# A change to a kernel

A Trainium2 kernel in Tile. Each change is traced through the code before it is run; then its result is given, and at the end why.

## The inputs

From the reference program:

~~~python
D_MODEL = 1024
BATCH = 1
SEQ = 2048
DEPTH = 1
HEAD_DIM = 64
N_Q_HEADS = 8
N_KV_HEADS = 2
Q_PER_KV = N_Q_HEADS // N_KV_HEADS
ATTN_WIDTH = N_Q_HEADS * HEAD_DIM
KV_WIDTH = N_KV_HEADS * HEAD_DIM
WINDOW = 128
ATTN_BLOCK = 128
ROPE_THETA = 10000.0
SSM_HEADS = 8
SSM_HEAD_DIM = 64
SSM_WIDTH = SSM_HEADS * SSM_HEAD_DIM
SSM_GROUPS = 2
HEADS_PER_GROUP = SSM_HEADS // SSM_GROUPS
D_STATE = 128
CONV_WIDTH = 4
CHUNK = 128
CONV_CH = SSM_WIDTH + 2 * SSM_GROUPS * D_STATE
MIX_WIDTH = ATTN_WIDTH + SSM_WIDTH
IN_PROJ = ATTN_WIDTH + 2 * KV_WIDTH + SSM_WIDTH + CONV_CH + SSM_HEADS
D_FF = -(-8 * D_MODEL // (3 * 256)) * 256
N_MOD = 6
EPS = 1e-6
kernel_name = "hymba_swa_sink_ssd_adaln_layer"
~~~

The reference program's inputs, by name, type and shape:

~~~text
x: float32 [1, 2048, 1024]
c: float32 [1, 1024]
positions: int32 [1, 2048]
w_ada: float32 [1, 1024, 6144]
b_ada: float32 [1, 6144]
norm1_w: float32 [1, 1024]
w_in: float32 [1, 1024, 2312]
conv_w: float32 [1, 4, 1024]
conv_b: float32 [1, 1024]
dt_bias: float32 [1, 8]
a_log: float32 [1, 8]
d_skip: float32 [1, 8]
attn_sinks: float32 [1, 8]
ssm_norm_w: float32 [1, 512]
w_out: float32 [1, 1024, 1024]
norm2_w: float32 [1, 1024]
w_gate_up: float32 [1, 1024, 5632]
w_down: float32 [1, 2816, 1024]
final_norm_w: float32 [1024]
~~~

## The kernel

This version passes the check below. Parts that the changes do not touch are left out, as marked.

~~~python
import math
from contextlib import ExitStack
import numpy as np
import concourse.bass as bass
import concourse.tile as tile
from concourse import mybir
from concourse.masks import make_identity
from concourse._compat import with_exitstack
F32 = mybir.dt.float32
F32R = mybir.dt.float32r
I32 = mybir.dt.int32
AF = mybir.ActivationFunctionType
ALU = mybir.AluOpType
P = 128
S = 2048
D = 1024
KT = D // P
T = 512
NB = S // T
NT = T // P
FF = 2816
NF = FF // P
G = 4
EPS = 1e-6
NEG = -1e30
RAW, SPLIT = 5, 6
TMP, M1, M2, M4 = 9, 3, 8, 4
RATIO, RATIO_UP = 1.6, 0.55
HALF = 32
ROPE_THETA = 10000.0
# ... lines 31 to 33 left out
PI_IN = float(np.nextafter(np.float32(math.pi), np.float32(0)))
ROUND = 1.5 * 2.0 ** 23
@with_exitstack
def hymba_layer(ctx, tc, xT, crow, pos, wada, vecs, rows, wq, wkv, wz, wx, wo, wgu, wd4, wd2, outT):
    nc = tc.nc
    cst = ctx.enter_context(tc.tile_pool(name="cst", bufs=1))
    wt = ctx.enter_context(tc.tile_pool(name="wt", bufs=1))
    fw = ctx.enter_context(tc.tile_pool(name="fw", bufs=1))
    mixing, projecting = ExitStack(), ExitStack()
    sb = mixing.enter_context(tc.tile_pool(name="mix", bufs=1, side="right"))
    ip = projecting.enter_context(tc.tile_pool(name="inp", bufs=1))
    pp = ctx.enter_context(tc.tile_pool(name="pp", bufs=1, space=bass.MemoryType.PSUM))
    dr = ctx.enter_context(tc.tile_pool(name="dr", bufs=1, space=bass.MemoryType.DRAM))
    def big(tag, bufs, dt=F32, pool=sb):
        return pool.tile([P, T], dt, name=tag, tag=tag, bufs=bufs)
    def pair(tag, bufs, dt=F32R, pool=sb):
        two = pool.tile([P, 2, T], dt, name=tag, tag=tag, bufs=bufs)
        return two[:, 0, :], two[:, 1, :]
    def bank(tag, bufs):
        return pp.tile([P, T], F32, name=tag, tag=tag, bufs=bufs)
    def dense():
        return bank("d", 4)
    def side_bank(i):
        return bank(("am", "at", "sm", "st")[i], 1)
    def tmp():
        return big("t", TMP, pool=fw)
    def m2(dt=F32):
        return big("m2", M2, dt)
    def m4():
        return sb.tile([P, 2, T], F32R, name="m4", tag="m4", bufs=M4)
    def m1():
        return small([P, 2 * P], "m1", M1)
    def norm_bank():
        return dense()
    def small(shape, name, bufs=2, dt=F32, pool=sb):
        return pool.tile(shape, dt, name=name, tag=name, bufs=bufs)
    def const(shape, name, dt=F32, pool=sb):
        return pool.tile(shape, dt, name=name, tag=name, bufs=1)
    vec = const([P, 116], "vec", pool=cst)
    nc.sync.dma_start(vec, vecs)
    row = const([P, 32], "row")
    nc.sync.dma_start(row, rows.broadcast_to([P, 32]))
    posi = const([P, S // P], "posi", I32, pool=ip)
    nc.sync.dma_start(posi, pos)
    csil = small([P, D], "csil", 1, pool=ip)
    nc.sync.dma_start(csil, crow.broadcast_to([P, D]))
    b_ada, n1w, n2w, fw_ = vec[:, 0:48], vec[:, 48:56], vec[:, 56:64], vec[:, 64:72]
    conv_w = vec[:, 72:104].rearrange("p (c i) -> p c i", i=4)
    conv_b, snw = vec[:, 104:112], vec[:, 112:116]
    dt_bias, a_log, d_skip, sinks = (row[:, i * 8:(i + 1) * 8] for i in range(4))
    ident = const([P, P], "ident", pool=cst)
    make_identity(nc, ident)
    ones = const([P, P], "ones", pool=cst)
    nc.gpsimd.memset(ones, 1.0)
    upper = const([P, P], "upper")
    nc.gpsimd.affine_select(out=upper, in_=ones, pattern=[[1, P]], compare_op=ALU.is_ge, fill=0.0,
                            base=0, channel_multiplier=-1)
    later_f = big("it", 3, pool=ip)[:, 0:P]
    nc.gpsimd.affine_select(out=later_f, in_=ones, pattern=[[-1, P]], compare_op=ALU.is_ge, fill=0.0,
                            base=-1, channel_multiplier=1)
# ... lines 94 to 100 left out
    nc.gpsimd.affine_select(out=amask[:, P:2 * P], in_=amask[:, P:2 * P], pattern=[[-1, P]],
                            compare_op=ALU.is_ge, fill=NEG, base=0, channel_multiplier=1)
    halo = const([P, 8, 3], "halo", pool=ip)
    nc.gpsimd.memset(halo, 0.0)
    invf = const([P, HALF], "invf", pool=ip)
    freqs = np.float32(ROPE_THETA) ** (-np.arange(HALF, dtype=np.float32) / np.float32(HALF))
    for j in range(HALF):
        nc.gpsimd.memset(invf[:, j:j + 1], float(freqs[j]))
    for i in range(2):
        cs, th = csil[:, i * T:(i + 1) * T], big("it", 3, pool=ip)
        nc.scalar.activation(th, cs, AF.Tanh, scale=0.5)
        nc.vector.scalar_tensor_tensor(cs, th, 1.0, cs, ALU.add, ALU.mult)
    mod = const([P, 48], "mod", pool=cst)
    def ada(i, tag, bufs, pool=sb):
        w = pool.tile([P, 2, T], F32, name=tag, tag=tag, bufs=bufs).rearrange("p h t -> p (h t)")
        load = nc.sync.dma_start(w, wada[i])
        dot = nc.vector.tensor_tensor_reduce(w, w, csil, 0.5, b_ada[:, i:i + 1], ALU.mult, ALU.add, mod[:, i:i + 1])
        return load, dot
    dsh = const([P, 4], "dsh", pool=cst)
    scl1 = const([P, 8], "scl1", pool=ip)
    scl2 = const([P, 8], "scl2", pool=cst)
    sh1, gate1, sh2, gate2 = (mod[:, i * 8:(i + 1) * 8] for i in (0, 2, 3, 5))
    cos = const([P, S // P, HALF], "cos", pool=ip)
    sin = const([P, S // P, HALF], "sin", pool=ip)
    def rope_tables():
        posf = const([P, S // P], "posf", pool=ip)
        nc.vector.tensor_copy(posf, posi)
        ang = big("it", 3, pool=ip)
        ang3 = ang.rearrange("p (t j) -> p t j", j=HALF)
        nc.vector.tensor_tensor(ang3, posf.unsqueeze(2).broadcast_to([P, S // P, HALF]),
                                invf.unsqueeze(1).broadcast_to([P, S // P, HALF]), ALU.mult)
        for dst, turn in ((sin, 0.0), (cos, 0.25)):
            k, r = big("it", 3, pool=ip), big("it", 3, pool=ip)
            nc.vector.tensor_scalar(k, ang, 1.0 / (2 * math.pi), turn, ALU.mult, ALU.add)
            nc.vector.tensor_scalar(k, k, ROUND, None, ALU.add)
            nc.vector.tensor_scalar(k, k, ROUND, turn, ALU.subtract, ALU.subtract)
            nc.vector.scalar_tensor_tensor(r, k, -TWO_PI_1, ang, ALU.mult, ALU.add)
            nc.vector.scalar_tensor_tensor(r, k, -TWO_PI_2, r, ALU.mult, ALU.add)
            nc.vector.scalar_tensor_tensor(r, k, -TWO_PI_3, r, ALU.mult, ALU.add)
            nc.vector.tensor_scalar(r, r, PI_IN, -PI_IN, ALU.min, ALU.max)
            nc.scalar.activation(dst.rearrange("p t j -> p (t j)"), r, AF.Sin)
    def rsqrt(y, ms, n, eng=nc.vector):
        scr = small([P, 3, 8], "rsq", 1, pool=cst)
        a, b, xh = (scr[:, i, :n] for i in range(3))
        nc.vector.tensor_scalar(a.bitcast(I32), ms.bitcast(I32), 1, None, ALU.logical_shift_right)
        nc.vector.tensor_scalar(y.bitcast(I32), a.bitcast(I32), -1.0, float(0x5F3759DF), ALU.mult, ALU.add)
        if eng is nc.gpsimd:
            eng.tensor_scalar(xh, ms, -0.5, 0.0, ALU.mult, ALU.add)
            for _ in range(3):
                eng.tensor_tensor(a, y, y, ALU.mult)
                eng.tensor_tensor(b, a, xh, ALU.mult)
                eng.tensor_scalar(a, b, 1.0, 1.5, ALU.mult, ALU.add)
                eng.tensor_tensor(y, a, y, ALU.mult)
            return
        for _ in range(3):
            nc.vector.tensor_tensor(a, y, y, ALU.mult)
            nc.vector.scalar_tensor_tensor(b, a, -0.5, ms, ALU.mult, ALU.mult)
            nc.vector.scalar_tensor_tensor(y, b, 1.5, y, ALU.add, ALU.mult)
# ... lines 159 to 161 left out
        split.last = nc.vector.tensor_tensor(lo, x, hi.bitcast(F32), ALU.subtract)
        return hi, lo
    turn = [0]
    def weight(src, n=T, share=False):
        raw = wt.tile([P, 528], F32, name="raw", tag="raw", bufs=RAW)
        two = wt.tile([P, 2, 528], F32R, name="w", tag="w", bufs=SPLIT)
        hi, lo = two[:, 0, :n], two[:, 1, :n]
        nc.sync.dma_start(raw[:, :n], src)
        nc.scalar.activation(hi, raw[:, :n], AF.Copy)
        turn[0] += share
        eng = nc.vector if share and turn[0] % 3 == 0 else nc.gpsimd
        eng.tensor_tensor(lo, raw[:, :n], hi.bitcast(F32), ALU.subtract)
        return hi, lo
    def mm3(out, ahi, alo, bhi, blo, first, last):
        nc.tensor.matmul(out, ahi, bhi, start=first, stop=False)
        nc.tensor.matmul(out, ahi, blo, start=False, stop=False)
        nc.tensor.matmul(out, alo, bhi, start=False, stop=last)
    def square_into(acc, x, first, eng=nc.gpsimd, tmp=tmp):
        if first:
            nc.scalar.activation(acc, x, AF.Square)
        else:
            sq = tmp()[:, 0:x.shape[1]]
            nc.scalar.activation(sq, x, AF.Square)
            eng.tensor_tensor(acc, acc, sq, ALU.add)
    def rstd(acc, eng=nc.vector, st=None):
        st, n = norm_bank() if st is None else st, acc.shape[1] // P
        for t in range(n):
            nc.tensor.matmul(st[:, 2 * t:2 * t + 2], acc[:, t * P:(t + 1) * P], ones[:, 0:2], start=True, stop=True)
        ms = small([P, NT], "ms", 2, pool=cst)[:, 0:n]
        nc.vector.tensor_scalar(ms, st[:, 0:2 * n].rearrange("p (t k) -> p t k", k=2)[:, :, 0], 1.0 / D, EPS,
                                ALU.mult, ALU.add)
        y = small([P, NT], "rstd", 5, pool=cst)[:, 0:n]
        rsqrt(y, ms, n, eng)
        return y
    def spread(y, eng=nc.vector, bc=None):
        dg, n = tmp(), y.shape[1]
        for t in range(n):
            spread.last = eng.tensor_scalar(dg[:, t * P:(t + 1) * P], ident, y[:, t:t + 1], 0.0, ALU.mult, ALU.add)
        bc = (norm_bank() if bc is None else bc)[:, 0:n * P]
        nc.tensor.matmul(bc, ones, dg[:, 0:n * P], start=True, stop=True)
        return bc
    def modulated(x, bc, scale, shift):
        h = tmp()
        nc.vector.scalar_tensor_tensor(h, x, scale, bc, ALU.mult, ALU.mult)
        hi, lo = pair("hl", 8, pool=ip)
        nc.scalar.activation(hi, h, AF.Identity, bias=shift)
        nc.vector.scalar_tensor_tensor(lo, h, shift, hi.bitcast(F32), ALU.add, ALU.subtract)
        return hi, lo
    def load_x(b, d):
        x = tmp()
        load_x.last = nc.sync.dma_start(x, xT[b, d])
        return x
    def norm1(b, h):
        acc = tmp()
        for d in range(KT):
            square_into(acc, load_x(b, d), d == 0)
        yield
        bc = spread(rstd(acc))
        yield
        for d in range(KT):
            h.append(modulated(load_x(b, d), bc, scl1[:, d:d + 1], sh1[:, d:d + 1]))
    q_d = [dr.tile([P, T], F32, name=f"q{t}") for t in range(S // P)]
    z_d = [dr.tile([P, T], F32, name=f"z{t}") for t in range(S // P)]
    kv_d = [dr.tile([P, 2 * P], F32, name=f"kv{t}") for t in range(S // P)]
    xs_d = [dr.tile([8, P, T], F32, name=f"xs{b}") for b in range(NB)]
    dt_of = {}
    def in_proj(b, h, after_first=None):
        dt_of[b] = small([P, NT, 8], "dt", 3)
        def tokens(srcs, n, toks):
            per = 2 if n == 256 else 1
            banks = [dense() for _ in range(len(toks) // per)]
            plan = [(i, t, banks[i // per][:, i % per * n:i % per * n + n]) for i, t in enumerate(toks)]
            for kp in range(KT // 2):
                whi, wlo = weight(srcs[kp], 2 * n)
                for e in range(2):
                    k, cs = 2 * kp + e, slice(e * n, (e + 1) * n)
                    for i, t, out in plan:
                        ts = slice(t * P, (t + 1) * P)
                        mm3(out, h[k][0][:, ts], h[k][1][:, ts], whi[:, cs], wlo[:, cs],
                            k == 0 and i % per == 0, k == KT - 1 and i % per == per - 1)
            return [(t, out) for _, t, out in plan]
        def tokens_by_k():
            qb = [dense() for _ in range(NT)]
            kvb = [side_bank(i) for i in range(NT)]
            for kp in range(KT // 2):
                with tc.issue_after(ready.ins):
                    ws = [weight(wq[0][kp], 512), weight(wq[1][kp], 512), weight(wkv[kp], 528)]
                for e in range(2):
                    k = 2 * kp + e
                    for t in range(NT):
                        ts = slice(t * P, (t + 1) * P)
                        for c in range(2):
                            cs = slice(e * 256, e * 256 + 256)
                            mm3(qb[t][:, c * 256:c * 256 + 256], h[k][0][:, ts], h[k][1][:, ts],
                                ws[c][0][:, cs], ws[c][1][:, cs], k == 0 and c == 0, k == KT - 1 and c == 1)
                        cs = slice(e * 264, e * 264 + 264)
                        mm3(kvb[t][:, 0:264], h[k][0][:, ts], h[k][1][:, ts], ws[2][0][:, cs], ws[2][1][:, cs],
                            k == 0, k == KT - 1)
            return ([(t, qb[t][:, c * 256:c * 256 + 256]) for c in range(2) for t in range(NT)],
                    [(t, kvb[t]) for t in range(NT)])
        def rope(dst, src, heads, gt):
            s4 = src.rearrange("p (h two j) -> p h two j", two=2, j=HALF)
            d4 = dst.rearrange("p (h two j) -> p h two j", two=2, j=HALF)
            tm = big("it", 3, pool=ip)[:, :heads * 64]
            t4 = tm.rearrange("p (h two j) -> p h two j", two=2, j=HALF)
            c = cos[:, gt, :].unsqueeze(1).broadcast_to([P, heads, HALF])
            s = sin[:, gt, :].unsqueeze(1).broadcast_to([P, heads, HALF])
            for i in range(2):
                nc.vector.tensor_tensor(d4[:, :, i, :], s4[:, :, i, :], c, ALU.mult)
                nc.vector.tensor_tensor(t4[:, :, i, :], s4[:, :, 1 - i, :], s, ALU.mult)
            for i, op in ((0, ALU.subtract), (1, ALU.add)):
                nc.gpsimd.tensor_tensor(d4[:, :, i, :], d4[:, :, i, :], t4[:, :, i, :], op)
        every = range(NT)
        def put_q(part, got):
            for t, ps in got:
                q = small([P, 256], "sq", 2, pool=ip)
                rope(q, ps, 4, b * NT + t)
                nc.sync.dma_start(q_d[b * NT + t][:, part * 256:part * 256 + 256], q)
        def put_kv(got):
            for t, ps in got:
                kv = small([P, 2 * P], "skv", 2, pool=ip)
                rope(kv[:, 0:P], ps[:, 0:P], 2, b * NT + t)
                nc.scalar.copy(kv[:, P:2 * P], ps[:, P:2 * P])
                nc.vector.tensor_tensor(dt_of[b][:, t, :], ps[:, 2 * P:2 * P + 8], dt_bias, ALU.add)
                nc.sync.dma_start(kv_d[b * NT + t], kv)
        def keys_values():
            for half in range(2):
                put_kv(tokens(wkv, 264, (2 * half, 2 * half + 1)))
                yield
        if b == 0:
            got_q, got_kv = tokens_by_k()
            after_first()
            put_q(0, got_q[:4])
            put_q(1, got_q[4:])
            put_kv(got_kv)
            yield
        else:
            for part in range(2):
                put_q(part, tokens(wq[part], 256, every))
                yield
            yield from keys_values()
        for c in range(8):
            ps = dense()
            for half in range(2):
                whi, wlo = weight(wx[c, half])
                for i in range(4):
                    k = 4 * half + i
                    ws = slice(i * P, (i + 1) * P)
                    mm3(ps, whi[:, ws], wlo[:, ws], h[k][0], h[k][1], k == 0, k == KT - 1)
            cin = small([P, T + 3], "cin", 2, pool=ip)
            nc.gpsimd.tensor_copy(cin[:, 0:3], halo[:, c, :])
            nc.scalar.copy(cin[:, 3:T + 3], ps)
# ... lines 314 to 331 left out
    spill = [dr.tile([8, P, T], F32, name=f"mix{b}") for b in range(NB)]
    mid = [dr.tile([8, P, T], F32, name=f"mid{b}") for b in range(NB)]
# ... lines 334 to 341 left out
        scr = m1()
# ... lines 343 to 346 left out
        nc.scalar.activation(u, u, AF.Exp, scale=-1.0)
# ... lines 348 to 359 left out
        alo = small([P, NT, 8], "alo", 1)
        nc.vector.tensor_copy(ahi, a)
        nc.vector.tensor_tensor(alo, a, ahi.bitcast(F32), ALU.subtract)
        ps = bank("st", 1)
# ... lines 364 to 369 left out
    def bc64(v):
        return v.unsqueeze(2).broadcast_to([P, 8, 64])
    def by_head(x):
        return x.rearrange("p (h d) -> p h d", d=64)
    def attentions(b):
        held = []
        def values_of(sms, slots, t):
            got = {}
            def one(j):
                if j == 0:
                    got["out"] = m2()
                if j % 2 == 0:
                    got["pT"] = [m4().rearrange("p h t -> p (h t)").rearrange("p (b j k) -> p b j k", b=4, j=2)
                                 for _ in range(2)]
                transposed(sms[j], got["pT"], len(slots), j % 2)
                if j % 2:
                    values(got["out"], got["pT"], slots, j // 2)
                if j == 3:
                    nc.sync.dma_start(spill[b][0:4, :, t * P:(t + 1) * P].rearrange("c p t -> p c t"),
                                      got["out"].rearrange("p (c t) -> p c t", c=4))
            return [lambda j=j: one(j) for j in range(4)]
        for t in range(NT):
            gt = b * NT + t
            q, kv = m2(), m1()
            nc.sync.dma_start(kv, kv_d[gt])
            nc.sync.dma_start(q, q_d[gt])
            slot = gt % 2
            slots = [slot] if gt == 0 else [1 - slot, slot]
            ps = bank("at", 1)
            nc.tensor.transpose(ps[:, 0:P], kv[:, 0:P], ident)
            for r in range(2):
                rs = slice(r * 64, (r + 1) * 64)
                nc.scalar.copy(k_ring[rs, 0, slot, r, :], ps[rs, 0:P])
                nc.vector.tensor_tensor(k_ring[rs, 1, slot, r, :], ps[rs, 0:P],
                                        k_ring[rs, 0, slot, r, :].bitcast(F32), ALU.subtract)
            ps = bank("at", 1)
            for j in range(4):
                nc.tensor.transpose(ps[:, j * P:(j + 1) * P], q[:, j * P:(j + 1) * P], ident)
            qT = m4()
            qhi, qlo = qT[:, 0, :], qT[:, 1, :]
            nc.scalar.activation(qhi, ps, AF.Copy, scale=0.125)
            nc.vector.scalar_tensor_tensor(qlo, ps, 0.125, qhi.bitcast(F32), ALU.mult, ALU.subtract)
            st = small([P, 4, 8], "ast", 1)
            yield
            sms = []
            for j in range(4):
                if held:
                    held.pop(0)()
                sms.append(scores(st, qhi, qlo, slots, j))
                if j % 2:
                    yield
            load_values(kv, slot)
            probabilities(st, sms, slots)
            held = values_of(sms, slots, t)
            yield
        for last in held:
            last()
        yield
    def load_values(kv, slot):
# ... lines 429 to 432 left out
        nc.gpsimd.tensor_tensor(vlo, v, vhi.bitcast(F32), ALU.subtract)
    def scores(st, qhi, qlo, slots, j):
        mx = st[:, 0, :]
        ns = len(slots)
# ... lines 437 to 439 left out
        for i, slot in enumerate(slots):
# ... lines 441 to 448 left out
        return sm
    def probabilities(st, sms, slots):
        mx, nm, den, es = (st[:, i, :] for i in range(4))
        ns = len(slots)
# ... lines 453 to 464 left out
        ps = bank("at", 1)
# ... lines 466 to 468 left out
        ps = ps[:, :2 * P * ns].rearrange("p (b k) -> p b k", k=P)
# ... lines 470 to 474 left out
        for s, slot in enumerate(slots):
# ... lines 476 to 481 left out
    def ssd(b, sp, t, gt, dst):
        dt, ahi, alo, ex = sp
        ts = slice(t * P, (t + 1) * P)
# ... lines 485 to 489 left out
        ps = bank("st", 1)
# ... lines 491 to 496 left out
        ps = bank("st", 1)
# ... lines 498 to 501 left out
        ps = bank("st", 1)
# ... lines 503 to 508 left out
        ms = []
# ... lines 510 to 543 left out
        st = bank("sm", 1)
# ... lines 545 to 551 left out
        else:
            nc.vector.tensor_copy(new, st)
        carry["state"] = new
        yield
        nc.vector.scalar_tensor_tensor(y, y, 0.5, z, ALU.mult, ALU.mult)
        ss = small([P, 2], "ss", 1)
        o = m2()
        for g in range(2):
            nc.scalar.activation(o[:, g * 256:(g + 1) * 256], y[:, g * 256:(g + 1) * 256], AF.Square, accum_out=ss[:, g:g + 1])
        nc.vector.tensor_scalar(ss, ss, 1.0 / 256, EPS, ALU.mult, ALU.add)
        rs = small([P, 2], "rs", 2)
        rsqrt(rs, ss, 2, nc.gpsimd)
        for g in range(2):
            gs = slice(g * 256, (g + 1) * 256)
            nc.scalar.activation(y[:, gs], y[:, gs], AF.Copy, scale=rs[:, g:g + 1])
        ps = bank("st", 1)
        for c in range(4):
            nc.tensor.transpose(ps[:, c * P:(c + 1) * P], y[:, c * P:(c + 1) * P], ident)
        o3 = o.rearrange("p (c t) -> p c t", c=4)
        for c in range(4):
            nc.scalar.activation(o3[:, c, :], ps[:, c * P:(c + 1) * P], AF.Copy, scale=snw[:, c:c + 1])
        nc.sync.dma_start(dst[4:8, :, ts].rearrange("c p t -> p c t"), o3)
        yield
    def ssds(b):
        sp = steps(b)
        yield
        gens = [ssd(b, sp, t, b * NT + t, spill[b]) for t in range(NT)]
        next(gens[0])
        yield
        for t in range(NT):
            for _ in range(3):
                next(gens[t])
                yield
            if t + 1 < NT:
                next(gens[t + 1])
                yield
            drain(gens[t])
            yield
    def out_proj(b, y_of, pool, bank_of, norm=None):
        mix = []
        for c in range(KT):
            m = tmp()
            nc.sync.dma_start(m, spill[b][c])
            mix.append(split(m, pair("mo", 8, pool=pool)))
            if c % 4 == 3:
                yield
        acc = tmp()
        for c in range(KT):
            ps = bank_of(c)
            for half in range(2):
                whi, wlo = weight(wo[c, half])
                for i in range(4):
                    k = 4 * half + i
                    ws = slice(i * P, (i + 1) * P)
                    mm3(ps, whi[:, ws], wlo[:, ws], mix[k][0], mix[k][1], k == 0, k == KT - 1)
            x = tmp()
            nc.sync.dma_start(x, xT[b, c])
            nc.vector.scalar_tensor_tensor(x, ps, gate1[:, c:c + 1], x, ALU.mult, ALU.add)
            nc.sync.dma_start(mid[b][c], x)
            square_into(acc, x, c == 0)
            yield
        y_of[b] = rstd(acc, st=norm and norm())
        yield
    act_d = [dr.tile([NF, 2, P, T], F32, name=f"act{s}") for s in range(2)]
# ... lines 616 to 618 left out
        eng = nc.vector if flip[0] % 2 else nc.gpsimd
        eng.tensor_tensor(lo, x, hi.bitcast(F32), ALU.subtract)
    def halves(x, eng):
        two = wt.tile([P, 2, 528], F32R, name="w", tag="w", bufs=SPLIT)
        hi, lo = two[:, 0, 0:T], two[:, 1, 0:T]
        nc.scalar.activation(hi, x, AF.Copy)
        eng.tensor_tensor(lo, x, hi.bitcast(F32), ALU.subtract)
        return hi, lo
    def load_w(src):
        raw = wt.tile([P, 528], F32, name="raw", tag="raw", bufs=RAW)[:, 0:T]
        nc.sync.dma_start(raw, src)
        return raw
    def operands(s, ops, bp, banks):
        bc = [spread(y_of[2 * s + j], bc=banks[j]) for j in range(2)]
        for n in ("b11", "b21", "b22", "t1", "t2", "t3", "t4"):
            ops[n] = []
        yield
        for k in range(4):
            h = {}
            for i in range(2):
                for j in range(2):
                    d = k + 4 * i
                    x = tmp()
                    nc.sync.dma_start(x, mid[2 * s + j][d])
                    nc.vector.scalar_tensor_tensor(x, x, scl2[:, d:d + 1], bc[j], ALU.mult, ALU.mult)
                    h[i, j] = x
            sh = [sh2[:, k + 4 * i:k + 4 * i + 1] for i in range(2)]
            for name, i, j in (("b11", 0, 0), ("b21", 1, 0), ("b22", 1, 1)):
                hi, lo = pair("b", 28, pool=bp)
                nc.scalar.activation(hi, h[i, j], AF.Identity, bias=sh[i])
                nc.vector.scalar_tensor_tensor(lo, h[i, j], sh[i], hi.bitcast(F32), ALU.add, ALU.subtract)
                ops[name].append((hi, lo))
            def keep(name, x):
                hi, lo = pair("b", 28, pool=bp)
                nc.scalar.activation(hi, x, AF.Copy)
                nc.gpsimd.tensor_tensor(lo, x, hi.bitcast(F32), ALU.subtract)
                ops[name].append((hi, lo))
            t1, t3 = tmp(), h[0, 1]
            nc.vector.tensor_tensor(t1, h[0, 1], h[0, 0], ALU.subtract)
            keep("t1", t1)
            nc.vector.scalar_tensor_tensor(t3, h[1, 1], dsh[:, k:k + 1], h[0, 1], ALU.add, ALU.subtract)
            keep("t3", t3)
            t2, t4 = h[1, 1], h[1, 0]
            nc.vector.scalar_tensor_tensor(t2, h[0, 0], sh[0], t3, ALU.add, ALU.add)
            keep("t2", t2)
            nc.vector.scalar_tensor_tensor(t4, h[1, 0], sh[1], t2, ALU.add, ALU.subtract)
            keep("t4", t4)
            yield
    def product(out, a, b, first):
        for k in range(4):
            ks = slice(k * P, (k + 1) * P)
            ahi, alo = a[0][:, ks], a[1][:, ks]
            bhi, blo = b[k]
            nc.tensor.matmul(out, ahi, bhi, start=first and k == 0, stop=False, skip_group_check=True)
            nc.tensor.matmul(out, ahi, blo, start=False, stop=False, skip_group_check=True)
            nc.tensor.matmul(out, alo, bhi, start=False, stop=k == 3, skip_group_check=True)
    def quad(s, f, ops, banks):
        a11, a21, a22, a12 = (load_w(wgu[f, u, half]) for u, half in ((0, 0), (1, 0), (1, 1), (0, 1)))
        w11 = halves(a11, nc.vector)
        s1, s2, s3, s4 = (big("s", 3, pool=fw) for _ in range(4))
        nc.gpsimd.tensor_tensor(s1, a21, a22, ALU.add)
        nc.gpsimd.tensor_tensor(s2, s1, a11, ALU.subtract)
        ws2 = halves(s2, nc.gpsimd)
        ws1 = halves(s1, nc.vector)
        nc.gpsimd.tensor_tensor(s3, a11, a21, ALU.subtract)
        ws3 = halves(s3, nc.gpsimd)
        w12 = halves(a12, nc.vector)
        nc.gpsimd.tensor_tensor(s4, a12, s2, ALU.subtract)
        ws4 = halves(s4, nc.gpsimd)
        w22 = halves(a22, nc.vector)
        pa, pb, pc, pd = banks
        u2, u3, c22 = tmp(), tmp(), tmp()
        product(pa, w11, ops["b11"], True)
        nc.scalar.activation(u2, pa, AF.Copy)
        yield
        product(pb, ws2, ops["t2"], True)
        nc.vector.tensor_tensor(u2, u2, pb, ALU.add)
        yield
        product(pc, ws1, ops["t1"], True)
        nc.scalar.activation(c22, pc, AF.Copy)
        yield
        product(pd, ws3, ops["t3"], True)
        nc.vector.tensor_tensor(u3, u2, pd, ALU.add)
        nc.gpsimd.tensor_tensor(c22, c22, u3, ALU.add)
        yield
        product(pa, w12, ops["b21"], False)
        g1, g2, c12 = tmp(), tmp(), tmp()
        nc.scalar.activation(g1, pa, AF.Tanh, scale=0.5)
        nc.vector.scalar_tensor_tensor(g1, g1, 1.0, pa, ALU.add, ALU.mult)
        yield
        product(pc, ws4, ops["b22"], False)
        nc.vector.tensor_tensor(c12, u2, pc, ALU.add)
        nc.scalar.activation(g2, c12, AF.Tanh, scale=0.5)
        nc.vector.scalar_tensor_tensor(g2, g2, 1.0, c12, ALU.add, ALU.mult)
        nc.gpsimd.tensor_tensor(g2, g2, c22, ALU.mult)
        nc.sync.dma_start(act_d[s][f, 1], g2)
        yield
        product(pd, w22, ops["t4"], False)
        nc.vector.tensor_tensor(u2, u2, pd, ALU.add)
        nc.vector.tensor_tensor(g1, g1, u2, ALU.mult)
        nc.sync.dma_start(act_d[s][f, 0], g1)
        yield
    def down(b, dn):
        x2 = [big("x2", 8, pool=dn) for _ in range(KT)]
        for c in range(KT):
            nc.sync.dma_start(x2[c], mid[b][c])
        for g in range(6):
            n = G if g < 5 else NF - 5 * G
            act = []
            for i in range(n):
                a = tmp()
                nc.sync.dma_start(a, act_d[b // 2][g * G + i, b % 2])
                hi, lo = pair("a", 8, pool=dn)
                nc.scalar.activation(hi, a, AF.Copy)
                lower(lo, a, hi)
                act.append((hi, lo))
            def columns(c, ts, w, at, sq=None):
                ps = dense()[:, ts]
                for i in range(n):
                    wc = slice(at + i * P, at + (i + 1) * P)
                    hi, lo = act[i]
                    mm3(ps, w[0][:, wc], w[1][:, wc], hi[:, ts], lo[:, ts], i == 0, i == n - 1)
                x = x2[c][:, ts]
                nc.vector.scalar_tensor_tensor(x, ps, gate2[:, c:c + 1], x, ALU.mult, ALU.add)
                if sq is not None:
                    square_into(sq[:, ts], x, c == 0, nc.gpsimd, tmp)
            if g < 5:
                for c in range(KT):
                    columns(c, slice(0, T), halves(load_w(wd4[g, c]), nc.gpsimd if c % 2 else nc.vector), 0)
                    yield
            else:
                ws = [halves(load_w(wd2[c]), nc.gpsimd if c % 2 else nc.vector) for c in range(4)]
                parts = 2 if b == NB - 1 else 1
                acc = tmp()
                for part in range(parts):
                    ts = slice(part * T // parts, (part + 1) * T // parts)
                    for c in range(KT):
                        columns(c, ts, ws[c // 2], c % 2 * n * P, acc)
                        yield
                    bc = spread(rstd(acc[:, ts], st=side_bank(2)), bc=side_bank(3))
                    for d in range(KT):
                        x = x2[d][:, ts]
                        nc.vector.scalar_tensor_tensor(x, x, fw_[:, d:d + 1], bc, ALU.mult, ALU.mult)
                        (nc.scalar if b == NB - 1 and d % 2 else nc.sync).dma_start(outT[b, d][:, ts], x)
    def drain(side):
        for _ in side:
            pass
    def first_norm():
        accs, h, x0 = [tmp(), tmp()], [], []
        for d in range(KT):
            if d % 2 == 0:
                x0.extend(pair("mo", 8, F32, pool=ip))
            x = x0[d]
            nc.sync.dma_start(x, xT[0, d])
            square_into(accs[d % 2], x, d < 2, nc.gpsimd if d % 2 else nc.vector)
        acc = accs[0]
        nc.vector.tensor_tensor(acc, acc, accs[1], ALU.add)
        ps = spread(rstd(acc, nc.gpsimd), nc.gpsimd)
        ready = spread.last
        bc = tmp()
        nc.scalar.copy(bc, ps)
        for d in range(KT):
            ada(8 + d, "mo", 8, ip)
            nc.vector.scalar_tensor_tensor(scl1[:, d:d + 1], mod[:, 8 + d:9 + d], 1.0, n1w[:, d:d + 1],
                                           ALU.add, ALU.mult)
            last = ada(d, "mo", 8, ip)
            if d == 3:
                mark = last[1]
            h.append(modulated(x0[d], bc, scl1[:, d:d + 1], sh1[:, d:d + 1]))
        return h, ready, last, mark
    h, ready, (last_load, last_dot), mark = first_norm()
    def after_first():
        with tc.issue_after(mark.ins):
            rope_tables()
    nc.scalar.activation(neg_a, a_log, AF.Exp)
    nc.vector.tensor_scalar(neg_a, neg_a, -1.0, None, ALU.mult)
    nc.vector.tensor_scalar(vec[:, 72:112], vec[:, 72:112], 0.5, None, ALU.mult)
    def rest_of_ada(after_load):
        for i in (*range(16, 24), *range(32, 40), *range(24, 32), *range(40, 48)):
            with tc.issue_after(after_load.ins), tc.issue_after(in_proj.last.ins):
                ada(i, "aw", 1, ip)
            if i == 39:
                nc.vector.scalar_tensor_tensor(scl2, mod[:, 32:40], 1.0, n2w, ALU.add, ALU.mult)
            if i == 31:
                nc.vector.tensor_tensor(dsh, sh2[:, 4:8], sh2[:, 0:4], ALU.subtract)
            yield
        nc.vector.tensor_scalar(gate2, gate2, 0.5, None, ALU.mult)
        yield
    y_of, sides, due, ada_rest = {}, [], [0.0], None
    def beside(main, ratio):
        for i, _ in enumerate(main):
            yield i
            if ada_rest is not None:
                next(ada_rest, None)
            due[0] += ratio
            while due[0] >= 1.0:
                due[0] -= 1.0
                while sides and next(sides[0], sides) is sides:
                    sides.pop(0)
    def finish(last):
        while last in sides:
            if next(sides[0], sides) is sides:
                sides.pop(0)
    def project(b, h):
        for i in beside(in_proj(b, h, after_first), RATIO):
            if i == (0 if b == 0 else 3):
                sides.append(attentions(b))
        sd = ssds(b)
        sides.append(sd)
        return sd
    ssd_of = {}
    for b in range(NB):
        ssd_of[b] = project(b, h)
        if b + 1 < NB:
            h = []
            if b == 0:
# ... lines 835 to 843 left out
    projecting.close()
    def quads(s, ops, banks):
        for f in range(NF):
            yield from quad(s, f, ops, banks(f))
    with tc.tile_pool(name="b0", bufs=1, reuse_waits="tile") as bp:
        ops = {}
        drain(operands(0, ops, bp, [dense(), dense()]))
        drain(beside(quads(0, ops, lambda f: [dense() for _ in range(4)]), RATIO_UP))
        finish(ssd_of[NB - 1])
    mixing.close()
    dn = ctx.enter_context(tc.tile_pool(name="dn", bufs=1, side="right", reuse_waits="tile"))
    with tc.tile_pool(name="op", bufs=1, reuse_waits="tile") as op:
        for b in (2, 3):
            sides.append(out_proj(b, y_of, op, lambda c: side_bank(c % 2), lambda: side_bank(2)))
        last = sides[-1]
        drain(beside(down(0, dn), 0.46))
        finish(last)
    bp = ctx.enter_context(tc.tile_pool(name="b1", bufs=1, reuse_waits="tile"))
    ops = {}
    sides.append(operands(1, ops, bp, [side_bank(0), side_bank(1)]))
    last = sides[-1]
    drain(beside(down(1, dn), 0.2))
    finish(last)
    drain(quads(1, ops, lambda f: [side_bank(i) if f % 2 else dense() for i in range(4)]))
    drain(down(2, dn))
    drain(down(3, dn))
_OUTS = [((1, S, D), "float32")]
def _layout(x, c, positions, w_ada, b_ada, norm1_w, w_in, conv_w, conv_b, dt_bias, a_log, d_skip, attn_sinks,
            ssm_norm_w, w_out, norm2_w, w_gate_up, w_down, final_norm_w):
    a = np.ascontiguousarray
    out = {}
    out["xT"] = a(x[0].T.reshape(KT, P, NB, T).transpose(2, 0, 1, 3))
    out["crow"] = a(c.reshape(1, D))
    out["pos"] = a(positions[0].reshape(S // P, P).T)
    out["wada"] = a(w_ada[0].T.reshape(48, P, D))
    cols = lambda v, n: v.reshape(n, P).T
    cw = conv_w[0].reshape(4, 8, P).transpose(2, 1, 0).reshape(P, 32)
    out["vecs"] = a(np.concatenate([cols(b_ada[0], 48), cols(norm1_w[0], 8), cols(norm2_w[0], 8),
                                    cols(final_norm_w, 8), cw, cols(conv_b[0], 8), cols(ssm_norm_w[0], 4)], axis=1))
    sk = attn_sinks[0].reshape(2, 4).T.reshape(8)
    out["rows"] = a(np.concatenate([dt_bias[0], a_log[0], d_skip[0], sk])[None])
    w = w_in[0]
    q = w[:, 0:512].reshape(D, 2, 4, 64).transpose(0, 2, 1, 3).reshape(D, 512)
    def moving(m, n):
        return m.reshape(4, 2, P, -1, n).transpose(3, 0, 2, 1, 4).reshape(-1, 4, P, 2 * n)
    out["wq"] = a(moving(q, 256))
    out["wkv"] = a(moving(np.concatenate([w[:, 512:768], w[:, 2304:2312]], axis=1), 264)[0])
    out["wz"] = a(moving(w[:, 768:1280], 256))
    def chunks(m, n):
        return m.reshape(2, 4, P, n, P).transpose(3, 0, 2, 1, 4).reshape(n, 2, P, 512)
    out["wx"] = a(chunks(w[:, 1280:2304], 8))
    wo = w_out[0]
# ... lines 896 to 903 left out
def build(nc, arrays):
    args = [nc.dram_tensor(f"in_{n}_dram", v.shape, mybir.dt.from_np(v.dtype), kind="ExternalInput").ap()
            for n, v in arrays.items()]
    out = nc.dram_tensor("out_0_dram", (NB, KT, P, T), F32, kind="ExternalOutput").ap()
# ... lines 908 to 919 left out
~~~

## The check

Each version is built for the chip and then run in the instruction-level simulator with its race detector on. The run must end, and the outputs must be finite and agree with the reference within bounds. A version can fail by a data race, a semaphore race, a deadlock, NaN or inf, wrong values, a read of memory that it has not written, or a refusal by the build. The simulator fills memory that was never written with NaN and refuses most reads of bytes that still belong to an earlier tile. Tile gives a tile its slot at its first write; tiles of one tag take their slots in the order in which the code first writes them, while other ready work may be reordered; a deadlock over slots is found when the kernel is built.

## Change 1, to the kernel above

~~~diff
--- before.py
+++ after.py
@@ -34,7 +34,7 @@
 PI_IN = float(np.nextafter(np.float32(math.pi), np.float32(0)))
 ROUND = 1.5 * 2.0 ** 23
 @with_exitstack
-def hymba_layer(ctx, tc, xT, crow, pos, wada, vecs, rows, wq, wkv, wz, wx, wo, wgu, wd4, wd2, outT):
+def hymba_layer(ctx, tc, xT, pos, wada, vecs, rows, wq, wkv, wz, wx, wo, wgu, wd4, wd2, outT):
     nc = tc.nc
     cst = ctx.enter_context(tc.tile_pool(name="cst", bufs=1))
     wt = ctx.enter_context(tc.tile_pool(name="wt", bufs=1))
@@ -69,17 +69,15 @@
         return pool.tile(shape, dt, name=name, tag=name, bufs=bufs)
     def const(shape, name, dt=F32, pool=sb):
         return pool.tile(shape, dt, name=name, tag=name, bufs=1)
-    vec = const([P, 116], "vec", pool=cst)
+    vec = const([P, 124], "vec", pool=cst)
     nc.sync.dma_start(vec, vecs)
     row = const([P, 32], "row")
     nc.sync.dma_start(row, rows.broadcast_to([P, 32]))
     posi = const([P, S // P], "posi", I32, pool=ip)
     nc.sync.dma_start(posi, pos)
-    csil = small([P, D], "csil", 1, pool=ip)
-    nc.sync.dma_start(csil, crow.broadcast_to([P, D]))
     b_ada, n1w, n2w, fw_ = vec[:, 0:48], vec[:, 48:56], vec[:, 56:64], vec[:, 64:72]
     conv_w = vec[:, 72:104].rearrange("p (c i) -> p c i", i=4)
-    conv_b, snw = vec[:, 104:112], vec[:, 112:116]
+    conv_b, snw, ccol = vec[:, 104:112], vec[:, 112:116], vec[:, 116:124]
     dt_bias, a_log, d_skip, sinks = (row[:, i * 8:(i + 1) * 8] for i in range(4))
     ident = const([P, P], "ident", pool=cst)
     make_identity(nc, ident)
@@ -106,16 +104,18 @@
     freqs = np.float32(ROPE_THETA) ** (-np.arange(HALF, dtype=np.float32) / np.float32(HALF))
     for j in range(HALF):
         nc.gpsimd.memset(invf[:, j:j + 1], float(freqs[j]))
-    for i in range(2):
-        cs, th = csil[:, i * T:(i + 1) * T], big("it", 3, pool=ip)
-        nc.scalar.activation(th, cs, AF.Tanh, scale=0.5)
-        nc.vector.scalar_tensor_tensor(cs, th, 1.0, cs, ALU.add, ALU.mult)
+    csil = const([P, 8, 2], "csil", pool=ip)
+    cth = const([P, 8], "cth", pool=ip)
+    nc.scalar.activation(cth, ccol, AF.Tanh, scale=0.5)
+    nc.vector.scalar_tensor_tensor(cth, cth, 1.0, ccol, ALU.add, ALU.mult)
+    nc.vector.tensor_scalar(csil, cth.unsqueeze(2).broadcast_to([P, 8, 2]), 0.5, None, ALU.mult)
     mod = const([P, 48], "mod", pool=cst)
-    def ada(i, tag, bufs, pool=sb):
-        w = pool.tile([P, 2, T], F32, name=tag, tag=tag, bufs=bufs).rearrange("p h t -> p (h t)")
+    def ada(i, tag, bufs, out):
+        w = ip.tile([P, 2, T], F32, name=tag, tag=tag, bufs=bufs).rearrange("p h t -> p (h t)")
         load = nc.sync.dma_start(w, wada[i])
-        dot = nc.vector.tensor_tensor_reduce(w, w, csil, 0.5, b_ada[:, i:i + 1], ALU.mult, ALU.add, mod[:, i:i + 1])
-        return load, dot
+        for k in range(KT):
+            nc.tensor.matmul(out, w[:, k * P:(k + 1) * P], csil[:, k, :], start=k == 0, stop=k == KT - 1)
+        return load
     dsh = const([P, 4], "dsh", pool=cst)
     scl1 = const([P, 8], "scl1", pool=ip)
     scl2 = const([P, 8], "scl2", pool=cst)
@@ -139,9 +139,9 @@
             nc.vector.scalar_tensor_tensor(r, k, -TWO_PI_3, r, ALU.mult, ALU.add)
             nc.vector.tensor_scalar(r, r, PI_IN, -PI_IN, ALU.min, ALU.max)
             nc.scalar.activation(dst.rearrange("p t j -> p (t j)"), r, AF.Sin)
-    def rsqrt(y, ms, n, eng=nc.vector):
-        scr = small([P, 3, 8], "rsq", 1, pool=cst)
-        a, b, xh = (scr[:, i, :n] for i in range(3))
+    def rsqrt(y, ms, n, eng=nc.vector, tag="rsq", pool=cst):
+        scr = small([P, 3, n], tag, 1, pool=pool)
+        a, b, xh = (scr[:, i, :] for i in range(3))
         nc.vector.tensor_scalar(a.bitcast(I32), ms.bitcast(I32), 1, None, ALU.logical_shift_right)
         nc.vector.tensor_scalar(y.bitcast(I32), a.bitcast(I32), -1.0, float(0x5F3759DF), ALU.mult, ALU.add)
         if eng is nc.gpsimd:
@@ -175,7 +175,7 @@
     def mm3(out, ahi, alo, bhi, blo, first, last):
         nc.tensor.matmul(out, ahi, bhi, start=first, stop=False)
         nc.tensor.matmul(out, ahi, blo, start=False, stop=False)
-        nc.tensor.matmul(out, alo, bhi, start=False, stop=last)
+        mm3.last = nc.tensor.matmul(out, alo, bhi, start=False, stop=last)
     def square_into(acc, x, first, eng=nc.gpsimd, tmp=tmp):
         if first:
             nc.scalar.activation(acc, x, AF.Square)
@@ -187,7 +187,7 @@
         st, n = norm_bank() if st is None else st, acc.shape[1] // P
         for t in range(n):
             nc.tensor.matmul(st[:, 2 * t:2 * t + 2], acc[:, t * P:(t + 1) * P], ones[:, 0:2], start=True, stop=True)
-        ms = small([P, NT], "ms", 2, pool=cst)[:, 0:n]
+        ms = small([P, NT], "ms", 1, pool=cst)[:, 0:n]
         nc.vector.tensor_scalar(ms, st[:, 0:2 * n].rearrange("p (t k) -> p t k", k=2)[:, :, 0], 1.0 / D, EPS,
                                 ALU.mult, ALU.add)
         y = small([P, NT], "rstd", 5, pool=cst)[:, 0:n]
@@ -225,7 +225,7 @@
     kv_d = [dr.tile([P, 2 * P], F32, name=f"kv{t}") for t in range(S // P)]
     xs_d = [dr.tile([8, P, T], F32, name=f"xs{b}") for b in range(NB)]
     dt_of = {}
-    def in_proj(b, h, after_first=None):
+    def in_proj(b, h):
         dt_of[b] = small([P, NT, 8], "dt", 3)
         def tokens(srcs, n, toks):
             per = 2 if n == 256 else 1
@@ -242,10 +242,8 @@
             return [(t, out) for _, t, out in plan]
         def tokens_by_k():
             qb = [dense() for _ in range(NT)]
-            kvb = [side_bank(i) for i in range(NT)]
             for kp in range(KT // 2):
-                with tc.issue_after(ready.ins):
-                    ws = [weight(wq[0][kp], 512), weight(wq[1][kp], 512), weight(wkv[kp], 528)]
+                ws = [weight(wq[c][kp], 512) for c in range(2)]
                 for e in range(2):
                     k = 2 * kp + e
                     for t in range(NT):
@@ -254,11 +252,7 @@
                             cs = slice(e * 256, e * 256 + 256)
                             mm3(qb[t][:, c * 256:c * 256 + 256], h[k][0][:, ts], h[k][1][:, ts],
                                 ws[c][0][:, cs], ws[c][1][:, cs], k == 0 and c == 0, k == KT - 1 and c == 1)
-                        cs = slice(e * 264, e * 264 + 264)
-                        mm3(kvb[t][:, 0:264], h[k][0][:, ts], h[k][1][:, ts], ws[2][0][:, cs], ws[2][1][:, cs],
-                            k == 0, k == KT - 1)
-            return ([(t, qb[t][:, c * 256:c * 256 + 256]) for c in range(2) for t in range(NT)],
-                    [(t, kvb[t]) for t in range(NT)])
+            return qb
         def rope(dst, src, heads, gt):
             s4 = src.rearrange("p (h two j) -> p h two j", two=2, j=HALF)
             d4 = dst.rearrange("p (h two j) -> p h two j", two=2, j=HALF)
@@ -289,17 +283,16 @@
                 put_kv(tokens(wkv, 264, (2 * half, 2 * half + 1)))
                 yield
         if b == 0:
-            got_q, got_kv = tokens_by_k()
-            after_first()
-            put_q(0, got_q[:4])
-            put_q(1, got_q[4:])
-            put_kv(got_kv)
+            for t, ps in enumerate(tokens_by_k()):
+                q = m2()
+                rope(q, ps, 8, t)
+                nc.sync.dma_start(q_d[t], q)
             yield
         else:
             for part in range(2):
                 put_q(part, tokens(wq[part], 256, every))
                 yield
-            yield from keys_values()
+        yield from keys_values()
         for c in range(8):
             ps = dense()
             for half in range(2):
@@ -560,7 +553,7 @@
             nc.scalar.activation(o[:, g * 256:(g + 1) * 256], y[:, g * 256:(g + 1) * 256], AF.Square, accum_out=ss[:, g:g + 1])
         nc.vector.tensor_scalar(ss, ss, 1.0 / 256, EPS, ALU.mult, ALU.add)
         rs = small([P, 2], "rs", 2)
-        rsqrt(rs, ss, 2, nc.gpsimd)
+        rsqrt(rs, ss, 2, nc.gpsimd, "rss", sb)
         for g in range(2):
             gs = slice(g * 256, (g + 1) * 256)
             nc.scalar.activation(y[:, gs], y[:, gs], AF.Copy, scale=rs[:, g:g + 1])
@@ -671,7 +664,7 @@
             bhi, blo = b[k]
             nc.tensor.matmul(out, ahi, bhi, start=first and k == 0, stop=False, skip_group_check=True)
             nc.tensor.matmul(out, ahi, blo, start=False, stop=False, skip_group_check=True)
-            nc.tensor.matmul(out, alo, bhi, start=False, stop=k == 3, skip_group_check=True)
+            mm3.last = nc.tensor.matmul(out, alo, bhi, start=False, stop=k == 3, skip_group_check=True)
     def quad(s, f, ops, banks):
         a11, a21, a22, a12 = (load_w(wgu[f, u, half]) for u, half in ((0, 0), (1, 0), (1, 1), (0, 1)))
         w11 = halves(a11, nc.vector)
@@ -718,9 +711,13 @@
         nc.vector.tensor_tensor(g1, g1, u2, ALU.mult)
         nc.sync.dma_start(act_d[s][f, 0], g1)
         yield
+    finish_of = {}
     def down(b, dn):
-        x2 = [big("x2", 8, pool=dn) for _ in range(KT)]
-        for c in range(KT):
+        x2 = []
+        def residual():
+            c = len(x2)
+            extra = c < 3 and b % 2 == 0
+            x2.append(big("s", 3, pool=fw) if extra else big("x2", 8, pool=dn))
             nc.sync.dma_start(x2[c], mid[b][c])
         for g in range(6):
             n = G if g < 5 else NF - 5 * G
@@ -744,22 +741,38 @@
                     square_into(sq[:, ts], x, c == 0, nc.gpsimd, tmp)
             if g < 5:
                 for c in range(KT):
+                    if g == 0:
+                        residual()
                     columns(c, slice(0, T), halves(load_w(wd4[g, c]), nc.gpsimd if c % 2 else nc.vector), 0)
+                    if g == 0 and c in (0, 2):
+                        norm_of_block_before(b)
                     yield
             else:
                 ws = [halves(load_w(wd2[c]), nc.gpsimd if c % 2 else nc.vector) for c in range(4)]
                 parts = 2 if b == NB - 1 else 1
                 acc = tmp()
+                def final(ts):
+                    y = rstd(acc[:, ts], st=side_bank(2))
+                    yield
+                    bc = spread(y, bc=side_bank(3))
+                    for d in range(KT):
+                        x = x2[d][:, ts]
+                        nc.vector.scalar_tensor_tensor(x, x, fw_[:, d:d + 1], bc, ALU.mult, ALU.mult)
+                        (nc.scalar if b == NB - 1 and d % 2 else nc.sync).dma_start(outT[b, d][:, ts], x)
+                    yield
                 for part in range(parts):
                     ts = slice(part * T // parts, (part + 1) * T // parts)
                     for c in range(KT):
                         columns(c, ts, ws[c // 2], c % 2 * n * P, acc)
                         yield
-                    bc = spread(rstd(acc[:, ts], st=side_bank(2)), bc=side_bank(3))
-                    for d in range(KT):
-                        x = x2[d][:, ts]
-                        nc.vector.scalar_tensor_tensor(x, x, fw_[:, d:d + 1], bc, ALU.mult, ALU.mult)
-                        (nc.scalar if b == NB - 1 and d % 2 else nc.sync).dma_start(outT[b, d][:, ts], x)
+                    if parts > 1:
+                        drain(final(ts))
+                    else:
+                        finish_of[b] = final(ts)
+    def norm_of_block_before(b):
+        if b - 1 in finish_of:
+            with tc.issue_after(mm3.last.ins):
+                next(finish_of[b - 1], None)
     def drain(side):
         for _ in side:
             pass
@@ -773,30 +786,29 @@
             square_into(accs[d % 2], x, d < 2, nc.gpsimd if d % 2 else nc.vector)
         acc = accs[0]
         nc.vector.tensor_tensor(acc, acc, accs[1], ALU.add)
-        ps = spread(rstd(acc, nc.gpsimd), nc.gpsimd)
-        ready = spread.last
-        bc = tmp()
-        nc.scalar.copy(bc, ps)
+        bc = spread(rstd(acc, st=side_bank(0)), bc=side_bank(1))
+        ps = side_bank(3)
+        one = const([P, 8], "one", pool=ip)
+        nc.vector.tensor_scalar(one, b_ada[:, 8:16], 1.0, None, ALU.add)
         for d in range(KT):
-            ada(8 + d, "mo", 8, ip)
-            nc.vector.scalar_tensor_tensor(scl1[:, d:d + 1], mod[:, 8 + d:9 + d], 1.0, n1w[:, d:d + 1],
-                                           ALU.add, ALU.mult)
-            last = ada(d, "mo", 8, ip)
-            if d == 3:
-                mark = last[1]
+            for i in (8 + d, d):
+                load = ada(i, "mo", 8, ps[:, 2 * i:2 * i + 2])
+            nc.vector.scalar_tensor_tensor(scl1[:, d:d + 1], ps[:, 2 * (8 + d):2 * (8 + d) + 1], one[:, d:d + 1],
+                                           n1w[:, d:d + 1], ALU.add, ALU.mult)
+            nc.vector.tensor_tensor(sh1[:, d:d + 1], ps[:, 2 * d:2 * d + 1], b_ada[:, d:d + 1], ALU.add)
             h.append(modulated(x0[d], bc, scl1[:, d:d + 1], sh1[:, d:d + 1]))
-        return h, ready, last, mark
-    h, ready, (last_load, last_dot), mark = first_norm()
-    def after_first():
-        with tc.issue_after(mark.ins):
-            rope_tables()
+        return h, load
+    rope_tables()
+    h, last_load = first_norm()
     nc.scalar.activation(neg_a, a_log, AF.Exp)
     nc.vector.tensor_scalar(neg_a, neg_a, -1.0, None, ALU.mult)
     nc.vector.tensor_scalar(vec[:, 72:112], vec[:, 72:112], 0.5, None, ALU.mult)
     def rest_of_ada(after_load):
         for i in (*range(16, 24), *range(32, 40), *range(24, 32), *range(40, 48)):
-            with tc.issue_after(after_load.ins), tc.issue_after(in_proj.last.ins):
-                ada(i, "aw", 1, ip)
+            ps = dense()[:, 0:2]
+            with tc.issue_after(after_load.ins):
+                ada(i, "aw", 1, ps)
+            nc.vector.tensor_tensor(mod[:, i:i + 1], ps[:, 0:1], b_ada[:, i:i + 1], ALU.add)
             if i == 39:
                 nc.vector.scalar_tensor_tensor(scl2, mod[:, 32:40], 1.0, n2w, ALU.add, ALU.mult)
             if i == 31:
@@ -820,8 +832,8 @@
             if next(sides[0], sides) is sides:
                 sides.pop(0)
     def project(b, h):
-        for i in beside(in_proj(b, h, after_first), RATIO):
-            if i == (0 if b == 0 else 3):
+        for i in beside(in_proj(b, h), RATIO):
+            if i == (2 if b == 0 else 3):
                 sides.append(attentions(b))
         sd = ssds(b)
         sides.append(sd)
@@ -855,16 +867,20 @@
     with tc.tile_pool(name="op", bufs=1, reuse_waits="tile") as op:
         for b in (2, 3):
             sides.append(out_proj(b, y_of, op, lambda c: side_bank(c % 2), lambda: side_bank(2)))
-        last = sides[-1]
-        drain(beside(down(0, dn), 0.46))
-        finish(last)
+        drain(beside(down(0, dn), 0.36))
+        rest = down(1, dn)
+        for _ in beside(rest, 0.8):
+            if not sides:
+                break
     bp = ctx.enter_context(tc.tile_pool(name="b1", bufs=1, reuse_waits="tile"))
     ops = {}
     sides.append(operands(1, ops, bp, [side_bank(0), side_bank(1)]))
     last = sides[-1]
-    drain(beside(down(1, dn), 0.2))
+    drain(beside(rest, 0.25))
     finish(last)
-    drain(quads(1, ops, lambda f: [side_bank(i) if f % 2 else dense() for i in range(4)]))
+    for i, _ in enumerate(quads(1, ops, lambda f: [side_bank(i) if f % 2 else dense() for i in range(4)])):
+        if i in (0, 2):
+            norm_of_block_before(2)
     drain(down(2, dn))
     drain(down(3, dn))
 _OUTS = [((1, S, D), "float32")]
@@ -873,13 +889,13 @@
     a = np.ascontiguousarray
     out = {}
     out["xT"] = a(x[0].T.reshape(KT, P, NB, T).transpose(2, 0, 1, 3))
-    out["crow"] = a(c.reshape(1, D))
     out["pos"] = a(positions[0].reshape(S // P, P).T)
-    out["wada"] = a(w_ada[0].T.reshape(48, P, D))
+    out["wada"] = a(w_ada[0].reshape(8, P, 48, P).transpose(2, 1, 0, 3).reshape(48, P, D))
     cols = lambda v, n: v.reshape(n, P).T
     cw = conv_w[0].reshape(4, 8, P).transpose(2, 1, 0).reshape(P, 32)
     out["vecs"] = a(np.concatenate([cols(b_ada[0], 48), cols(norm1_w[0], 8), cols(norm2_w[0], 8),
-                                    cols(final_norm_w, 8), cw, cols(conv_b[0], 8), cols(ssm_norm_w[0], 4)], axis=1))
+                                    cols(final_norm_w, 8), cw, cols(conv_b[0], 8), cols(ssm_norm_w[0], 4),
+                                    cols(c[0], 8)], axis=1))
     sk = attn_sinks[0].reshape(2, 4).T.reshape(8)
     out["rows"] = a(np.concatenate([dt_bias[0], a_log[0], d_skip[0], sk])[None])
     w = w_in[0]
~~~

### Trace

1. The hunks, in diff order.
   - Signature drops `crow`.
   - `vec` becomes 124 columns, with `ccol = vec[:, 116:124]`.
   - `csil` becomes `[P, 8, 2]`, with a new `cth`.
   - `ada` becomes eight matmuls into a PSUM slice.
   - `rsqrt` takes a tag and a pool; scratch is `[P, 3, n]`.
   - `mm3.last` is recorded, in `product` too.
   - `ms` goes to one buffer.
   - Block 0 of `in_proj` drops the KV side banks, ropes 8 heads into `m2()`, then runs `keys_values()`.
   - The SSD `rsqrt` uses `"rss"` in `sb`.
   - `down` takes some residual tiles from tag `s` and defers its final norm through `finish_of` and `norm_of_block_before`.
   - `first_norm` uses side banks 0, 1 and 3. `rope_tables()` runs earlier.
   - `rest_of_ada` uses a `dense()` bank.
   - Attention for block 0 starts at i == 2.
   - The tail splits `down(1)` in two.
   - `_layout` changes `wada` and `vecs`.

2. Does the matmul form of `ada` compute the same product? `w_ada[0].reshape(8, P, 48, P).transpose(2, 1, 0, 3)` gives [i, p, k, m], so `w[:, k*P:(k+1)*P]` holds rows k·128+p and columns i·128+m. `cols(c[0], 8)` gives c[k·128+p] at [p, k]. `csil` is 0.5·(tanh(c/2)+1)·c, which is silu, in two equal columns. The output at m, summed over p and k, is the modulation; column 0 is read. `scl1` is (ps + (b+1))·n1w and `sh1` is ps + b. Both agree with the old formulas.

3. Are the bytes of `ccol` written and kept? The `vecs` DMA fills all 124 columns: 48+8+8+8+32+8+4+8 = 124. The later halving touches `vec[:, 72:112]` only. The argument list follows `arrays.items()`, where `crow` also disappears; the final call in `build` is left out.

4. Can the sixteen groups in one bank destroy each other? Group i writes columns 2i and 2i+1, up to column 31, with `start=k == 0` and `stop=k == KT - 1`. The next group starts only after the previous one's eighth matmul in PE order. The Trainium skill's PSUM page says that such a start clears the bits of the bank and leaves the data. A finished group has no more additions to make, so its sums survive. DVE reads earlier columns while PE goes on to later ones of the same bank; Tile tracks overlap per bank and serialises the two engines, so no collision follows.

5. Bank and slot use in `first_norm`. `st` is bank am, `bc` is at, `ps` is st; no KV bank is wanted now. `bc` stays in PSUM for eight `modulated` calls, each with `x` in SBUF, so there is one PSUM tensor input. In `scl1`, `ps` is the PSUM tensor, with `one` and `n1w` in SBUF. Tag `mo` has 8 slots: x0 holds four at first, which leaves at least four to the sixteen `ada` tiles, each freed by its matmuls.

6. Moved `rope_tables()`: it needs `posi`, `invf`, `cos` and `sin`, all declared and loaded above it. In tag `it` (3 buffers), `ang`, `k` and `r` are live together; the second turn's `k` and `r` follow the release of the first pair. The earlier `later_f` tile is consumed in left-out lines 94 to 100, before it.

7. Block 0 projections. The four `qb` banks have 512 columns: c == 0 starts the bank, c == 1 finds cleared bits and overwrites its own columns, as coded by `k == 0 and c == 0`. `rope(q, ps, 8, t)` takes 512 columns of `it` and 512 of `m2`; `cos[:, t, :]` broadcasts over 8 heads. The stored order is part 0 then part 1, equal to `put_q`. `keys_values` then takes two dense banks per half. Yields are i = 0 after q, 1 and 2 after the halves, so at i == 2 every `kv_d` write and every `dt_of[0]` column is already traced. Attention reads follow their writes.

8. `rest_of_ada`: is `dense()` starved? Each step takes one bank, matmuls into it, and one DVE add releases it. `tokens` with n = 256 or 264 takes two banks for the shown calls; a convolution channel takes one. `issue_after(after_load.ins)` binds only same-engine loads to an earlier load. The line that starts this generator lies in 835 to 843, left out, so its argument cannot be checked.

9. Scratch. `rsq` with n of 4 or 2 shares one slot sized to the larger; `ms` with one buffer is written, read by `rsqrt` and released before the next `rstd` in trace order. `rss` has two columns for `ss`. Nothing indexes beyond n.

10. Residual slots, by hand.
    - `down(0)`: c = 0..2 take all three `s` tiles (the `quads(0)` users are done), c = 3..7 take five of eight `x2`.
    - `down(1)`: c = 0, 1, 2 take the last three. After column 0 the first `next` runs `rstd` for block 0; after column 2 the second scales and stores all eight tiles.
    - Residual 3 is traced after that, and its slot comes from block 0's x2[3]. So the wait points to earlier work.
    - `down(2)` takes three `s` and five `x2`; block 1's eight were finished at i = 0 and 2 of `quads(1)`.
    - `down(3)` takes three free `x2`, then block 2's, after c == 2. Block 3 runs its two parts at once through `drain(final(ts))`.

11. Could `issue_after(mm3.last.ins)` close a cycle? `mm3.last` is always the newest traced matmul, so edges go from later PE work to earlier work. At c == 2 that matmul needs residual 2 only later, in DVE, and no slot held by block 0's final. Exhausted generators are met with `next(..., None)`, as when `down(2)` calls for block 1 again.

12. Does deferred `acc` exhaust `t` (9 slots)? One extra tile lives from the end of `down(0)` until column 0 of `down(1)`, beside one `out_proj` acc and short-lived tiles. In `quads(1)` one acc is added to six quad tiles, until i = 0; `spread` adds one at i = 2. The total stays within nine.

13. Final-norm banks: side 2 and side 3. In `down(1)`, `out_proj` uses 0, 1 and briefly 2; `operands(1)` holds 0 and 1. In `quads(1)` f = 0 is on dense banks, and the final for block 1 finishes at i = 2, before f = 1 takes the side banks.

14. The tail. `out_proj` yields 11 times each, 22 in all. Forty-eight steps at 0.36 give about 17, and about eight steps at 0.8 of `down(1)` empty `sides`, well before its 48 end. Breaking closes `beside` but not `rest`, which is still named, so `drain(beside(rest, 0.25))` resumes it with about 40 steps, about ten side steps for the five yields of `operands`. `finish(last)` covers any rest. Pool `op` closes with no live user traced later, and `y_of[2]` and `y_of[3]` exist. Tag `rstd` holds those two plus one final, within five.

15. Weighing: no printed line gives a fault. The riskiest new access is the `x2` reuse in `down(1)`, closed by `if g == 0 and c in (0, 2): norm_of_block_before(b)`, which comes before residual 3. Left-out lines 835 to 843 keep some doubt. The forecast is a pass.

Verdict before the run: it passes the check (chance of passing: 77 in 100).

### Result

The version passed the check. It also gave the right result on a Trainium2 chip.

## Why change 1 passed

A near version deadlocked:

~~~text
DeadlockException: Deadlock detected!
Tile x2_20472 (needed by I-20473, InstDMACopy from kernel.py::721) is waiting for a slot of tag 'x2' (without tag= or offset=, a tile's tag is its name) of pool 'dn' (bufs=8); all of that tag's slots are held by x2_15739, x2_15780, x2_15843, x2_16054, x2_16075, x2_20409, x2_20430, x2_20451.
Tile s_17086 (needed by I-17090, InstTensorTensor from kernel.py::672) is waiting for a slot of tag 's' (without tag= or offset=, a tile's tag is its name) of pool 'fw' (bufs=3); all of that tag's slots are held by s_15929, s_15992, s_16033.
[cut]
~~~

From that version to this one:

~~~diff
--- before.py
+++ after.py
@@ -717,5 +717,5 @@
         def residual():
             c = len(x2)
-            extra = c < 3 if b % 2 == 0 else 2 < c < 6
+            extra = c < 3 and b % 2 == 0
             x2.append(big("s", 3, pool=fw) if extra else big("x2", 8, pool=dn))
             nc.sync.dma_start(x2[c], mid[b][c])
~~~

The easiest break was the loan of tag `s` (`bufs=3` in the message) to residuals. `quad` writes `s1` to `s4` from that tag, and in `quads(1)` block 1's final norm is still deferred: its scaling is traced at i == 2, under `tc.issue_after(mm3.last.ins)`.

In the near version `2 < c < 6` put block 1's residuals 3, 4 and 5 in `s`. Likely they are the message's `s_15929, s_15992, s_16033`. `s_17086`, for an `InstTensorTensor` in `quad`, waits for them. They are freed only by the final, whose `spread` matmul must follow `product(pc, ws1, ...)`, and `ws1` comes from `s1`. That closes the cycle. The `x2` wait follows from it: five listed holders would be block 1's residuals and three those of `down(2)`.

The line `extra = c < 3 and b % 2 == 0` keeps all eight of block 1's residuals in `x2`. Block 0's three `s` tiles are released by its final after `c == 2` of `down(1)`, before `quads(1)`; block 2 borrows them after it. The rule, from code and message: a slot's release must not depend on work that waits for that slot.

The trace in hindsight. The forecast was right. Step 10 decided it: block 0 and block 2 take `s`, block 1 takes eight `x2`, and block 0's final precedes residual 3 of `down(1)`. One sentence of step 11 is too wide: `mm3.last` is not "always the newest traced matmul", since only `mm3` and `product` set it and the matmuls of `rstd`, `spread` and `ada` do not. At each call of `norm_of_block_before` it is the newest, so that step's edges do go from later PE work to earlier work. Its gap is that neither step 10 nor step 11 asked whether `s1` to `s4` of `quads(1)` find `s` free while block 1's final is deferred; step 11 tested the edge only at c == 2. Recounted: 124 columns of `vec`, 22 yields of `out_proj`, 48 of `down`, five of `operands` hold. Step 8 rested on the left-out start of `rest_of_ada`; the result settles that doubt, and, for step 12, that nine slots of `t` suffice.

To carry over. When a deferred finish holds tiles in a tag lent by another phase, check that every slot it holds is released without needing work of the phase that writes that tag next, including the `issue_after` edges on the finish.
